# A change to a kernel

A Trainium2 kernel in raw Bass. Each change is traced through the code before it is run; then its result is given, and at the end why.

## The inputs

From the reference program:

~~~python
D_MODEL = 1024
BATCH = 1
SEQ = 256
DEPTH = 2
GDN_HEADS = 4
GDN_DK = 128
GDN_DV = 128
CONV_WIDTH = 4
GDN_CHUNK = 64
ATT_HEADS = 4
ATT_DH = 128
IDX_HEADS = 4
IDX_DH = 64
TOPK_MAX = 256
Q_BLOCK = 128
GLA_HEADS = 4
GLA_DK = D_MODEL // 2 // GLA_HEADS
GLA_DV = D_MODEL // GLA_HEADS
GLA_RANK = 16
GLA_TAU = 16.0
GLA_CHUNK = 64
N_GROUPS = 4
EXPERTS_PER_GROUP = 8
N_EXPERTS = N_GROUPS * EXPERTS_PER_GROUP
TOP_K_EXPERTS = 2
D_EXPERT = 512
MOE_BLOCK = 128
ROPE_THETA = 10000.0
EPS = 1e-6
GDN_QK = GDN_HEADS * GDN_DK
GDN_V = GDN_HEADS * GDN_DV
ATT_W = ATT_HEADS * ATT_DH
EVEN_SPLITS = [GDN_QK, GDN_QK, GDN_V, GDN_V, GDN_HEADS, GDN_HEADS,
               ATT_W, ATT_W, ATT_W, IDX_HEADS * IDX_DH, IDX_DH, IDX_HEADS]
EVEN_IN = int(sum(EVEN_SPLITS))
EVEN_MIX = GDN_V + ATT_W
ODD_SPLITS = [GLA_HEADS * GLA_DK, GLA_HEADS * GLA_DK, GLA_HEADS * GLA_DV,
              GLA_HEADS * GLA_DV, GLA_RANK]
ODD_IN = int(sum(ODD_SPLITS))
ODD_MIX = GLA_HEADS * GLA_DV
def setup_inputs(seed=0):
    out = dict(first_inputs(seed))
    for name, value in second_inputs(seed + 1).items():
        if name != "x":
            out[name + "_2"] = value
    return out
def setup_inputs(seed=0):
    import zlib
    import numpy as np
    out = dict(_drawn_inputs(seed))
    spreads = {}
    factors = {'norm_mix': 2.814,
     'gdn_dt_bias': 8.0,
     'gdn_out_norm': 6.363,
     'gla_b_gate2': 3.718,
     'gla_out_norm': 8.0,
     'router_group_b': 8.0,
     'router_exp_b': 5.638,
     'b_gate_2': 8.0,
     'b_forget_2': 64.0,
     'mla_q_norm_2': 8.0,
     'mla_kv_norm_2': 8.0,
     'conv_b_2': 5.904,
     'conv_ln_g_2': 7.117,
     'conv_ln_b_2': 8.0,
     'b_router_group_2': 8.0,
     'b_router_expert_2': 7.271}
    for name, (base, spread) in spreads.items():
        noise = np.random.default_rng([zlib.crc32(name.encode()), seed]).standard_normal(out[name].shape)
        drawn = base * np.exp(spread * noise) if base else spread * noise
        out[name] = jnp.asarray(drawn.astype(out[name].dtype))
    for name, factor in factors.items():
        out[name] = (out[name] * factor).astype(out[name].dtype)
    return out
~~~

## The kernel

This version passes the check below. Parts that the changes do not touch are left out, as marked.

~~~python
from contextlib import ExitStack
import concourse.bass as bass
import concourse.mybir as mybir
import numpy as np
ALU = mybir.AluOpType
ACT = mybir.ActivationFunctionType
F32 = mybir.dt.float32
I32 = mybir.dt.int32
U32 = mybir.dt.uint32
AX = mybir.AxisListType
P = 128
D = 1024
KD = D // P
S = 256
NT = S // P
H = 4
CH = 64
NCH = S // CH
# ... lines 19 to 23 left out
NR = 6
SLOT = 4096
# ... lines 26 to 34 left out
EARLY = ("ones", "small", "quarters", "inv", "c", "norm_mix0", "ada_b0")
# ... lines 36 to 88 left out
def rows(v):
# ... lines 90 to 121 left out
class Engine:
# ... lines 123 to 128 left out
    def skip(self, name, n=1):
        base, k = self.seen.setdefault(name, (0, 0))
        self.seen[name] = (base, k + n)
    def due(self, name, n=1):
        if self.loops:
            assert name in self.loops[-1][0] or n == 0, f"{name} in a loop"
        self.skip(name, n)
        return self.value(name)
    def enter(self, i, per, start=0):
# ... lines 138 to 142 left out
        self.loops.append((per, saved))
    def leave(self, passes):
        per, saved = self.loops.pop()
        for name, k in per.items():
# ... lines 147 to 150 left out
dve_step act_step
inputs_in constants_in moment_ready glr_ready x_ready scaled_ready unit_done lin_read silu_c ada_copied ada_columns ada_read
sq_ready sum_ready rstd_ready norm_ready root_ready var_ready
table_arg table_ready conv_done conv_silu rot_ready rope_ready dots_ready relu_ready keep_ready
logits_ready max_ready exp_ready probs_ready turned turned_read attn_ready attn_read
# ... lines 156 to 162 stand in the diff
starts_ready slots_ready sorted_done sorted_even sorted_odd gathered xg_ready silu_ready hid_ready hid_turned hidT_ready results_ready gated_ready gated_turned gatedT_ready sum_done
mla_norm sb_pre sb_soft sb_rev sb_prob
fox_gate fox_cum fox_row convg_ready gate_read
branch_read gts_read gts_ready fill_read
stored
""".split()
def build(nc, a, vec_at, vec_w, dense_at, out):
    ctx = ExitStack()
    with ctx:
        slab_words = NR * SLOT + vec_w + 2 * KD * S + 2 * S + 18517
        slab = ctx.enter_context(nc.sbuf_tensor("slab", [P, slab_words], F32))
        psum = ctx.enter_context(nc.psum_tensor("psum", [P, 8, 512], F32))
        sems = {n: ctx.enter_context(nc.semaphore(n)) for n in SIGNALS}
# ... lines 176 to 178 left out
        for s in range(NR):
            sems[f"slot{s}"] = ctx.enter_context(nc.semaphore(f"slot{s}"))
        def view(at, *dims):
            n = int(np.prod(dims))
            assert 0 <= at and at + n <= slab_words, (at, dims, slab_words)
            v = slab[:, at:at + n]
            if len(dims) == 2:
                v = v.rearrange("p (a b) -> p a b", a=dims[0])
            if len(dims) == 3:
                v = v.rearrange("p (a b c) -> p a b c", a=dims[0], b=dims[1])
            return v
        ring = view(0, NR, SLOT)
        VEC = NR * SLOT
# ... lines 192 to 200 left out
        def v(name, *dims):
            at, n = vec_at[name]
            return view(VEC + at, *(dims or (n,)))
        ident, ones = v("ident"), v("ones")
        small = v("small")
        EPS6, EPS5, ONE, LQ, ZERO = (small[:, j:j + 1] for j in range(5))
        def banks(b, n, *dims):
            r = psum[:, b:b + n, :].rearrange("p a b -> p (a b)")
            m = int(np.prod(dims))
            r = r[:, 0:m]
            if len(dims) == 2:
                r = r.rearrange("p (a b) -> p a b", a=dims[0])
            if len(dims) == 3:
                r = r.rearrange("p (a b c) -> p a b c", a=dims[0], b=dims[1])
            return r
# ... lines 216 to 219 left out
        mm = nc.tensor.matmul
        V, A = nc.vector, nc.scalar
# ... lines 222 to 250 left out
        def _(sp):
            early = max(sum(vec_at[n]) for n in EARLY)
            sp.dma_start(vec[:, 0:early], a["vec"][:, 0:early]).then_inc(sems["inputs_in"], 16)
            sp.dma_start(xT.rearrange("p k n -> p (k n)"), a["xT"]).then_inc(sems["inputs_in"], 16)
            at = [0, 0, [None] * NR]
            def fill(f, free):
# ... lines 257 to 259 left out
                src, n = f
                sp.dma_start(ring[:, s, 0:n], src[:, 0:n]).then_inc(sems[f"slot{s}"], 16)
# ... lines 262 to 279 left out
            for l in range(2):
                if l == 0:
                    phase(ada1, ADA_FREE, ADA_FIRST)
                    phase(even_fills[0:2], EVEN_FREE[0:2], 0)
                    sp.dma_start(vec[:, early:], a["vec"][:, early:]).then_inc(sems["constants_in"], 16)
# ... lines 285 to 311 left out
        def accumulate(out_ap, pairs):
            for n, (lhs, rhs) in enumerate(pairs):
                ins = mm(out_ap, lhs, rhs, start=(n == 0), stop=(n == len(pairs) - 1), skip_group_check=True)
            return ins
        class Units:
# ... lines 317 to 323 left out
            def bank(self):
# ... lines 325 to 329 left out
        def pe_features(u, s, src, c0, first=None, width=512):
# ... lines 331 to 339 left out
        def pe_tokens(u, s, src, c0, n, tile, k=KD):
# ... lines 341 to 343 left out
        def act_unit(q, b, dst, func=ACT.Copy, n=512, shape=None, **kw):
            q.e.wait_ge(sems["unit_done"], q.due("unit_done"))
            src = psum[:, b % 4, 0:n]
            if shape is not None:
                src = src.rearrange("p (a b) -> p a b", a=shape)
            return A.activation(dst, src, func, **kw).then_inc(sems["lin_read"], 1)
        NSQ = view(A0 + 3200, KD, S)
        def act_squares(q, dst, wait=True):
            for b in range(KD // 2):
# ... lines 353 to 355 left out
                A.activation(dst[:, c, :], xT[:, c, :], ACT.Square, scale=D ** -0.5).then_inc(sems["sq_ready"], 1)
            act_root_table(q)
        def pe_square_sum(q, sq, bank, mean=False):
            for k in range(KD):
                if k % 2 == 0:
                    q.e.wait_ge(sems["sq_ready"], q.due("sq_ready"))
# ... lines 362 to 364 left out
            ins.then_inc(sems["moment_ready"], 1)
        def act_root_table(q):
            A.activation(ROOT, ONE, ACT.Sqrt)
        def act_root(q, dst, src):
            q.e.wait_ge(sems["moment_ready"], q.due("moment_ready"))
            A.activation(dst, src, ACT.Sqrt, bias=EPS6).then_inc(sems["root_ready"], 1)
        def dve_norm(q, gain, dst, done):
            q.e.wait_ge(sems["root_ready"], q.due("root_ready"))
            q.skip("moment_ready")
            V.reciprocal(rstd[:, 0, :], rstd[:, 0, :]).then_inc(sems["dve_step"], 1)
            q.e.wait_ge(sems["dve_step"], q.due("dve_step"))
# ... lines 376 to 395 left out
        def act_ada_rows(q, j, bank):
            q.e.wait_ge(sems["unit_done"], q.due("unit_done"))
            A.activation(ada_rows[:, j % 2, :], psum[:, bank, :], ACT.Copy).then_inc(sems["ada_copied"], 1)
# ... lines 399 to 428 left out
        def dve_ada(q, l, steps, first, last):
            q.e.wait_ge(sems["ada_read"], q.due("ada_read", steps))
            V.tensor_tensor(modc[:, first:last], mod_raw[:, l, first:last], v(f"ada_b{l}")[:, first:last], ALU.add).then_inc(sems["dve_step"], 1)
            q.e.wait_ge(sems["dve_step"], q.due("dve_step"))
        def dve_coef(q, half, gain):
            V.scalar_tensor_tensor(out=coef, in0=modc[:, 24 * half + 8:24 * half + 16], scalar=1.0, in1=gain,
                                   op0=ALU.add, op1=ALU.mult).then_inc(sems["dve_step"], 1)
            q.e.wait_ge(sems["dve_step"], q.due("dve_step"))
# ... lines 437 to 452 left out
            V.tensor_tensor(w, w, along(gain, NG + E), ALU.mult).then_inc(sems["dve_step"], 1)
            q.e.wait_ge(sems["dve_step"], q.due("dve_step"))
            V.tensor_reduce(sums[:, 0, :], tmp.rearrange("p k n -> p n k"), AX.X, ALU.add)
            V.tensor_reduce(sums[:, 1, :], w.rearrange("p k n -> p n k"), AX.X, ALU.add).then_inc(sems["weights_pre"], 1)
        def pe_router_weights(q, at, bank):
            q.e.wait_ge(sems["weights_pre"], q.due("weights_pre"))
            mm(psum[:, bank, 0:72], ones, view(at + 288, 72), start=True, stop=True).then_inc(sems["weights_sum"], 1)
# ... lines 460 to 467 left out
        def pe_turn_tokens(q, m, b, turn_banks, rbank):
# ... lines 469 to 477 left out
            for k in (2 * b, 2 * b + 1):
                ins = mm(psum[0:NG + E, rbank, 0:S], w[:, k, :], xT[:, k, :], start=(k == 0), stop=(k == KD - 1),
                         skip_group_check=True)
# ... lines 481 to 486 left out
                ins.then_inc(sems["router_turned"], 1)
# ... lines 488 to 492 left out
        def dve_token_scales(q, m):
            q.e.wait_ge(sems["dve_step"], q.due("dve_step"))
            for t in range(NT):
                ins = V.bn_aggr(spread[:, t, :], stats[:, t].rearrange("p a b -> p (a b)"))
            ins.then_inc(sems["dve_step"], 1)
            q.e.wait_ge(sems["dve_step"], q.due("dve_step"))
            mean, var = spread[:, :, 0], spread[:, :, 1]
            if m < 2:
                V.tensor_tensor(power, mean, mean, ALU.mult).then_inc(sems["dve_step"], 1)
                q.e.wait_ge(sems["dve_step"], q.due("dve_step"))
# ... lines 503 to 508 left out
                ins.then_inc(sems["dve_step"], 1)
                q.e.wait_ge(sems["dve_step"], q.due("dve_step"))
                ins = V.scalar_tensor_tensor(out=nmean, in0=mean, scalar=-1.0, in1=invs, op0=ALU.mult, op1=ALU.mult)
            ins.then_inc(sems["scale_ready"], 1)
            q.e.wait_ge(sems["scale_ready"], q.due("scale_ready"))
        def act_token_scales(q, m, turn_banks, rbank):
            q.skip("x_ready", 4)
# ... lines 516 to 518 left out
            A.activation(raw[0:NG + E, :], psum[0:NG + E, rbank, 0:S], ACT.Copy).then_inc(sems["router_read"], 1)
            q.e.wait_ge(sems["spread_ready"], q.due("spread_ready"))
            A.activation(power, power, ACT.Sqrt, bias=EPS6 if m < 2 else EPS5).then_inc(sems["spread_root"], 1)
            q.e.wait_ge(sems["scale_ready"], q.due("scale_ready"))
            q.e.wait_ge(sems["tokens_turned"], q.due("tokens_turned", 4))
            for t in range(NT):
                for n in range(2):
                    ins = A.activation(xN[:, t, 512 * n:512 * n + 512].rearrange("p (a b) -> p a b", a=2),
# ... lines 527 to 544 stand in the diff
                            pe_router_weights(q, weights_at, turn_banks[2])
                        else:
                            pe_turn_tokens(q, m, n - 1, turn_banks, out_banks[0])
            pe_turn_tokens(q, m, 3, turn_banks, out_banks[0])
        def dve_residual(q, m, out_banks, turn_banks):
            gate0 = 16
            for b, bank in enumerate(out_banks):
                q.e.wait_ge(sems["unit_done"], q.due("unit_done"))
                if m < 2:
                    for j in range(2):
                        k = 2 * b + j
                        ins = V.scalar_tensor_tensor(out=xT[:, k, :], in0=psum[:, bank, S * j:S * j + S],
# ... lines 557 to 566 left out
            dve_token_stats(q, 3, turn_banks).then_inc(sems["dve_step"], 1)
            dve_token_scales(q, m)
        class Attention:
# ... lines 570 to 584 left out
                                       op0=ALU.mult, op1=op).then_inc(sems["dve_step"], 1)
                q.e.wait_ge(sems["dve_step"], q.due("dve_step"))
# ... lines 587 to 593 left out
            def dve_probs(self, q, t):
                q.e.wait_ge(sems["exp_ready"], q.due("exp_ready"))
                V.reciprocal(self.sums[:, t, :], self.sums[:, t, :]).then_inc(sems["dve_step"], 1)
                q.e.wait_ge(sems["dve_step"], q.due("dve_step"))
                V.tensor_tensor(self.lg[:, t], self.lg[:, t], along(self.sums[:, t, :], S), ALU.mult)\
                    .then_inc(sems["probs_ready"], 1)
            def pe_turn(self, q):
                turned = banks(self.turn, 3, H, 3, P)
# ... lines 602 to 606 left out
                ins.then_inc(sems["turned"], 1)
            def act_turned(self, q):
                q.e.wait_ge(sems["turned"], q.due("turned"))
                A.activation(self.pT, banks(self.turn, 3, H, 3, P), ACT.Copy).then_inc(sems["turned_read"], 1)
            def pe_values(self, q, v_of, out_of):
                q.e.wait_ge(sems["turned_read"], q.due("turned_read"))
                for j in range(H):
                    h = self.order[j]
                    o = out_of(h)
                    mm(o, v_of(h, 0), self.pT[:, j, 0:2, :].rearrange("p a b -> p (a b)"), start=True, stop=False,
                       skip_group_check=True)
# ... lines 618 to 626 left out
        zs = view(A0 + 6180, H, S)
        mix = view(A0 + 7204, KD, S)
        ada_rows = view(A0 + 7204, 2, 512)
        R0 = A0 + 9252
# ... lines 631 to 641 left out
            V.tensor_copy(tab_f, tab_pos).then_inc(sems["dve_step"], 1)
            q.e.wait_ge(sems["dve_step"], q.due("dve_step"))
            for j, pos in ((0, 0), (1, 0), (2, 1)):
                V.tensor_scalar(tab_r, tab_f[:, pos, :], inv[:, j:j + 1], None, ALU.mult).then_inc(sems["dve_step"], 1)
                q.e.wait_ge(sems["dve_step"], q.due("dve_step"))
                V.tensor_scalar(tab_k, tab_r, 1.0 / TWO_PI, ROUND, ALU.mult, ALU.add).then_inc(sems["dve_step"], 1)
                q.e.wait_ge(sems["dve_step"], q.due("dve_step"))
                V.tensor_scalar(tab_k, tab_k, ROUND, None, ALU.subtract).then_inc(sems["dve_step"], 1)
                q.e.wait_ge(sems["dve_step"], q.due("dve_step"))
                V.scalar_tensor_tensor(out=tab_r, in0=tab_k, scalar=-C1, in1=tab_r, op0=ALU.mult, op1=ALU.add).then_inc(sems["dve_step"], 1)
                q.e.wait_ge(sems["dve_step"], q.due("dve_step"))
                V.scalar_tensor_tensor(out=tab_r, in0=tab_k, scalar=-C2, in1=tab_r, op0=ALU.mult, op1=ALU.add).then_inc(sems["dve_step"], 1)
                q.e.wait_ge(sems["dve_step"], q.due("dve_step"))
                V.tensor_scalar(tab_arg[:, j, 0, :], tab_r, PI, -PI, ALU.min, ALU.max)
                V.tensor_scalar(tab_r, tab_r, np.pi / 2, None, ALU.add).then_inc(sems["dve_step"], 1)
                q.e.wait_ge(sems["dve_step"], q.due("dve_step"))
                V.tensor_scalar(tab_k, tab_r, PI, -TWO_PI, ALU.is_gt, ALU.mult).then_inc(sems["dve_step"], 1)
                q.e.wait_ge(sems["dve_step"], q.due("dve_step"))
                V.tensor_tensor(tab_r, tab_r, tab_k, ALU.add).then_inc(sems["dve_step"], 1)
                q.e.wait_ge(sems["dve_step"], q.due("dve_step"))
                ins = V.tensor_scalar(tab_arg[:, j, 1, :], tab_r, PI, -PI, ALU.min, ALU.max)
                if j < 2:
                    ins.then_inc(sems["dve_step"], 1)
                    q.e.wait_ge(sems["dve_step"], q.due("dve_step"))
# ... lines 666 to 740 left out
                    ins.then_inc(sems["dve_step"], 1)
                    q.e.wait_ge(sems["dve_step"], q.due("dve_step"))
# ... lines 743 to 764 left out
                V.tensor_tensor(x, x, over(c, n), ALU.mult).then_inc(sems["dve_step"], 1)
                q.e.wait_ge(sems["dve_step"], q.due("dve_step"))
                ins = V.tensor_tensor(x, x, t1[:, 0:n, :], ALU.add)
                if n > 1:
                    ins.then_inc(sems["dve_step"], 1)
                    q.e.wait_ge(sems["dve_step"], q.due("dve_step"))
# ... lines 771 to 790 left out
                    V.tensor_scalar(score, relu[:, n, :], w, None, ALU.mult).then_inc(sems["dve_step"], 1)
                    q.e.wait_ge(sems["dve_step"], q.due("dve_step"))
                else:
                    V.scalar_tensor_tensor(out=score, in0=relu[:, n, :], scalar=w, in1=score,
                                           op0=ALU.mult, op1=ALU.add).then_inc(sems["dve_step"], 1)
                    q.e.wait_ge(sems["dve_step"], q.due("dve_step"))
# ... lines 797 to 802 left out
                V.max(best, work).then_inc(sems["dve_step"], 1)
                q.e.wait_ge(sems["dve_step"], q.due("dve_step"))
                V.match_replace(work, best, work, TAKEN).then_inc(sems["dve_step"], 1)
                q.e.wait_ge(sems["dve_step"], q.due("dve_step"))
            V.tensor_scalar(keep[:, t, :], work, (NEG + TAKEN) / 2, OFF, ALU.is_gt, ALU.mult).then_inc(sems["dve_step"], 1)
            q.e.wait_ge(sems["dve_step"], q.due("dve_step"))
# ... lines 809 to 835 left out
                dve_keep(q, t).then_inc(sems["dve_step"], 1)
                q.e.wait_ge(sems["dve_step"], q.due("dve_step"))
# ... lines 838 to 848 left out
        osq = view(R0 + 3072, 2 * H, S)
# ... lines 850 to 864 left out
            A.activation(nsq, cv[:, 0:8, :], ACT.Square).then_inc(sems["sq_ready"], 1)
        def pe_delta_norm(q):
            q.e.wait_ge(sems["sq_ready"], q.due("sq_ready"))
# ... lines 868 to 880 left out
            q.e.wait_ge(sems["dve_step"], q.due("dve_step"))
            V.scalar_tensor_tensor(out=g2, in0=g1, scalar=-1.0, in1=g1, op0=ALU.mult, op1=ALU.max).then_inc(sems["dve_step"], 1)
            q.e.wait_ge(sems["dve_step"], q.due("dve_step"))
            V.tensor_scalar(g1, g1, 0.0, None, ALU.max).then_inc(sems["gate_pre"], 1)
        def act_gates(q):
            q.e.wait_ge(sems["gate_pre"], q.due("gate_pre"))
            A.activation(beta, beta, ACT.Sigmoid)
            A.activation(g3, g2, ACT.Exp, scale=-1.0).then_inc(sems["act_step"], 1)
# ... lines 889 to 893 left out
            V.tensor_tensor(g1, g1, g3, ALU.add).then_inc(sems["dve_step"], 1)
            q.e.wait_ge(sems["dve_step"], q.due("dve_step"))
# ... lines 896 to 1036 left out
        def dve_inverse(q):
# ... lines 1038 to 1045 left out
            V.tensor_tensor(Pt, over(ident, TH), Lt, ALU.subtract).then_inc(sems["tri_read"], 1)
# ... lines 1047 to 1070 left out
        def pe_delta_scan(q):
            q.e.wait_ge(sems["state_ready"], q.due("state_ready"))
            for c in range(NCH):
# ... lines 1074 to 1082 left out
                for h in range(H):
                    o = banks(4, 2, H, S)[:, h, CH * c:CH * c + CH]
                    mm(o, Sst[:, h, :], cv[:, h, CH * c:CH * c + CH], start=True, stop=False, skip_group_check=True)
                    ins = mm(o, vnew[:, h, :], decT[:, t * H + h, CH * par:CH * par + CH], start=False, stop=True,
                             skip_group_check=True)
# ... lines 1088 to 1096 left out
        def dve_delta_scan(q):
# ... lines 1098 to 1100 left out
            for c in range(NCH):
# ... lines 1102 to 1106 left out
                if c < NCH - 1:
                    q.e.wait_ge(sems["dstate_ready"], q.due("dstate_ready"))
                    q.e.wait_ge(sems["scan_out"], q.due("scan_out"))
                    for h in range(H):
                        ins = V.scalar_tensor_tensor(
                            out=Sst[:, h, :], in0=Sst[:, h, :], scalar=egrow[:, h, CH * c + CH - 1:CH * c + CH],
                            in1=psum[:, 1, P * h:P * h + P], op0=ALU.mult, op1=ALU.add)
                    ins.then_inc(sems["state_ready"], 1)
# ... lines 1115 to 1139 stand in the diff
            pe_rope(q)
            pe_sparse(q)
            q.e.wait_ge(sems["attn_read"], q.due("attn_read"))
# ... lines 1143 to 1150 stand in the diff
            act_sparse(q)
            act_mats(q)
            act_delta_ada(q)
            act_delta_out(q)
            q.skip("unit_done", 4)
        def dve_even(q):
            q.e.wait_ge(sems["constants_in"], q.due("constants_in", 16))
            q.skip("unit_done", 17 + sum(ADA_STEPS))
# ... lines 1159 to 1181 left out
        eq, ek, eb, ed = (view(A0 + 9472 + 1024 * j, H, S) for j in range(4))
# ... lines 1183 to 1186 left out
        gsq = view(A0, KD, S)
# ... lines 1188 to 1220 left out
        def pe_gla_fill(q, n):
# ... lines 1222 to 1224 left out
            if j == 0 and c >= 2:
                q.e.wait_ge(sems["fill_read"], q.due("fill_read"))
# ... lines 1227 to 1230 left out
        def act_gla_fill(q, c):
            q.e.wait_ge(sems["unit_done"], q.due("unit_done"))
            A.activation(gr[:, 2 * c:2 * c + 2, :], banks(c % 2, 1, 2, S), ACT.Silu).then_inc(sems["fill_read"], 1)
        def dve_gla_gates(q):
# ... lines 1235 to 1240 left out
            V.scalar_tensor_tensor(out=eq, in0=la, scalar=-1.0, in1=la, op0=ALU.mult, op1=ALU.max).then_inc(sems["exp_arg"], 1)
            q.e.wait_ge(sems["exp_done"], q.due("exp_done"))
            V.scalar_tensor_tensor(out=ek, in0=la, scalar=0.0, in1=eq, op0=ALU.min, op1=ALU.subtract).then_inc(sems["dve_step"], 1)
# ... lines 1244 to 1249 left out
            mid, last = c[:, :, CH // 2 - 1], c[:, :, CH - 1]
            cut = 80.0 * TAU
            V.tensor_tensor(eq.rearrange("p h (c i) -> p (h c) i", i=CH), c, along(mid, CH), ALU.subtract).then_inc(sems["dve_step"], 1)
            q.e.wait_ge(sems["dve_step"], q.due("dve_step"))
            V.tensor_tensor(ed.rearrange("p h (c i) -> p (h c) i", i=CH), c, along(last, CH), ALU.subtract)
            V.tensor_scalar(eq, eq, cut, -cut, ALU.min, ALU.max).then_inc(sems["dve_step"], 1)
            q.e.wait_ge(sems["dve_step"], q.due("dve_step"))
            V.tensor_copy(ebl, last).then_inc(sems["exp_arg"], 1)
        def act_gla_gates(q):
            q.e.wait_ge(sems["exp_arg"], q.due("exp_arg"))
            A.activation(eq, eq, ACT.Exp, scale=-1.0).then_inc(sems["act_step"], 1)
            q.e.wait_ge(sems["act_step"], q.due("act_step"))
            A.activation(eq, eq, ACT.Ln, bias=ONE).then_inc(sems["exp_done"], 1)
        def act_gla_gates2(q):
# ... lines 1264 to 1267 left out
            A.activation(ebl, ebl, ACT.Exp, scale=1.0 / TAU).then_inc(sems["act_step"], 1)
            q.e.wait_ge(sems["act_step"], q.due("act_step"))
            A.activation(eq, eq, ACT.Exp, scale=1.0 / TAU).then_inc(sems["exp_done"], 1)
# ... lines 1271 to 1297 left out
        def pe_gla_scan(q):
            q.e.wait_ge(sems["att_read"], q.due("att_read"))
            outs = banks(4, 4, 2 * H, S)
            for c in range(NCH):
# ... lines 1302 to 1308 left out
                for h in range(H):
                    for i in range(2):
                        o = outs[:, 2 * h + i, CH * c:CH * c + CH]
                        mm(o, gS[:, h, P * i:P * i + P], eb[:, h, CH * c:CH * c + CH], start=True, stop=False, skip_group_check=True)
                        ins = mm(o, gv[:, t, S * h + P * i:S * h + P * i + P], att[:, par, t * H + h, :], start=False, stop=True,
                                 skip_group_check=True)
                ins.then_inc(sems["scan_out"], 1)
                pe_gla_fill(q, c)
            pe_gla_fill(q, NCH)
        def dve_gla_scan(q):
            for c in range(NCH - 1):
                q.e.wait_ge(sems["dstate_ready"], q.due("dstate_ready"))
                q.e.wait_ge(sems["scan_out"], q.due("scan_out"))
                for h in range(H):
                    ins = V.scalar_tensor_tensor(out=gS[:, h, :], in0=gS[:, h, :], scalar=ebl[:, NCH * h + c:NCH * h + c + 1],
                                                 in1=psum[:, 2 + h // 2, S * (h % 2):S * (h % 2) + S], op0=ALU.mult, op1=ALU.add)
                ins.then_inc(sems["state_ready"], 1)
            q.skip("dstate_ready")
            q.skip("scan_out")
# ... lines 1328 to 1373 stand in the diff
            act_gla_out(q)
            q.skip("unit_done", 4)
        def dve_gla(q):
            q.skip("unit_done", 13)
            dve_gla_gates(q)
            dve_gla_qk(q)
            q.skip("lin_read", 4)
# ... lines 1381 to 1385 left out
            dve_router_weights2(q, 1, GLA_TURN[2])
            dve_residual(q, 1, GLA_OUT, GLA_TURN)
# ... lines 1388 to 1426 left out
        def pe_ranks(q, rbank):
            q.e.wait_ge(sems["route_done"], q.due("route_done"))
            mm(psum[:, rbank, 128:192], v("cum"), chosen.rearrange("p a b -> p (a b)"), start=True, stop=False,
               skip_group_check=True)
            mm(psum[:, rbank, 160:224], ones, over(chosen[:, 0, :], NT), start=False, stop=False, skip_group_check=True)
            mm(psum[:, rbank, 192:224], ones, chosen[:, 1, :], start=False, stop=True, skip_group_check=True)\
                .then_inc(sems["ranks_ready"], 1)
        def dve_route(q, m, rbank):
# ... lines 1435 to 1475 left out
            V.tensor_tensor(rank, psum[:, rbank, 128:192].rearrange("p (t e) -> p t e", t=NT), chosen, ALU.mult).then_inc(sems["dve_step"], 1)
# ... lines 1477 to 1480 left out
            ins.then_inc(sems["place_ready"], 1)
            q.e.wait_ge(sems["place_ready"], q.due("place_ready"))
            V.tensor_reduce(most, counts, AX.X, ALU.max)
            V.tensor_tensor_scan(starts_f, ones[:, 0:E], counts, 0.0, ALU.mult, ALU.add).then_inc(sems["dve_step"], 1)
# ... lines 1485 to 1503 left out
        def dve_route2(q):
# ... lines 1505 to 1519 left out
            V.reciprocal(den, den).then_inc(sems["dve_step"], 1)
# ... lines 1521 to 1530 left out
        def pe_clear(which):
            for b in which:
                mm(psum[:, b, :], v("zeros"), v("causal"), start=True, stop=False, skip_group_check=True)
        def pe_gather(q):
            for k in range(KD):
# ... lines 1536 to 1542 stand in the diff
                if k >= 2:
                    read = "sorted_odd" if k % 2 else "sorted_even"
                    q.e.wait_ge(sems[read], q.due(read))
                accumulate(psum[:, 2 + k % 2, :],
                           [(xN[:, t, P * k:P * k + P], order[:, 0, t, :]) for t in range(NT)])\
# ... lines 1548 to 1550 left out
        def act_sort(q, m):
            gain, shift = gains(m)
            for k in range(0, KD, 2):
                q.e.wait_ge(sems["sorted_done"], q.due("sorted_done", 1 + (k > 0)))
                A.activation(xs[:, k, 0:2 * S], psum[:, 2, :], ACT.Identity, scale=gain[:, k:k + 1], bias=shift[:, k:k + 1])\
                    .then_inc(sems["sorted_even"], 1)
            q.skip("sorted_done")
# ... lines 1558 to 1573 left out
        def pe_pair(q, kind, first, sort):
# ... lines 1575 to 1609 left out
            for half in range(2):
                for f in range(fc):
                    for e in range(2):
                        row = f if kind == 1 else 2 * e + f
                        ins = mm(psum[CAP * e:CAP * e + CAP, 2 + half, :], hidT[:, f, CAP * e:CAP * e + CAP],
                                 sl(down[e], 4)[:, row, 512 * half:512 * half + 512], start=(f == 0), stop=(f == fc - 1),
                                 skip_group_check=True)
            ins.then_inc(sems["unit_done"], 1)
            q.e.wait_ge(sems["gated_ready"], q.due("gated_ready"))
            for t in range(NT):
                ins = nc.tensor.transpose(psum[:, 1, P * t:P * t + P], gated[:, t].rearrange("p a b -> p (a b)"), ident)
            ins.then_inc(sems["gated_turned"], 1)
# ... lines 1622 to 1633 stand in the diff
        def window(e, at):
            first = e.value_load(starts[0:1, at:at + 1] if isinstance(at, int) else starts[0:1, bass.ds(at, 1)],
                                 min_val=0, max_val=2 * S)
            return xs[:, :, bass.ds(first, CAP)]
        def act_pair(q, kind, ahead, sort=None):
# ... lines 1639 to 1641 left out
            if sort is not None:
# ... lines 1643 to 1645 left out
            if ahead is not None:
# ... lines 1647 to 1673 left out
        def pe_experts(q, kind, passes):
            n = PAIRS[kind]
            per = {f"slot{(q.slot + j) % NR}": 16 for j in range(NR)}
# ... lines 1677 to 1685 left out
        def pe_finish(q, m):
# ... lines 1687 to 1698 left out
            q.e.wait_ge(sems["scale_ready"], q.due("scale_ready"))
# ... lines 1700 to 1712 left out
        def dve_finish(q, m):
# ... lines 1714 to 1732 left out
            scale, centre = psum[:, 4, 0:S], psum[:, 4, S:2 * S]
# ... lines 1734 to 1738 left out
            else:
                for b in range(4):
                    x = xT[:, 2 * b:2 * b + 2, :]
                    V.tensor_tensor(x, x, over(scale, 2), ALU.mult).then_inc(sems["dve_step"], 1)
# ... lines 1743 to 1785 left out
        def pe_over(pe, m, src, fc, gates_turned, results_read):
            with pe.If(pe.value_load(flags[0:1, m:m + 1]) > CAP):
                pe.wait_ge(sems["gatedT_ready"], gates_turned)
                pe.wait_ge(sems["results_ready"], results_read)
                mm(psum[:, 0, 0:P], v("zeros"), ident, start=True, stop=True).then_inc(over_sem(m, "used"), 1)
# ... lines 1791 to 1843 left out
        def pool_over(pool, m, w, fc):
            group = 2 if fc == 4 else 4
            pool.wait_ge(sems["starts_ready"], m + 1)
            with pool.If(pool.value_load(flags[0:1, m:m + 1]) > CAP):
                with pool.Fori(0, E // group) as i:
                    for g in range(group):
                        for f in range(fc):
                            pool.wait_ge(over_sem(m, "used"), i * (group * fc) + (g * fc + f + 1))
                            for j in range(2):
                                if fc == 4:
                                    src = w[i, 2 * j + g].rearrange("p (k n) -> p k n", k=KD)[:, :, P * f:P * f + P]
                                else:
                                    src = w[i, 3 * (g // 2) + g % 2].rearrange("p (k n) -> p k n", k=KD)[:, :, 256 * j + P * f:256 * j + P * f + P]
# ... lines 1857 to 1875 stand in the diff
            if m >= 2:
                q.e.wait_ge(sems["norm_ready"], q.due("norm_ready", KD))
            pe_over(q.e, m, src, 4 if kind == 1 else 2, q.value("gatedT_ready") + 1, q.value("results_ready") + 2)
            pe_finish(q, m)
        def act_moe(q, m, kind, turn_banks, rbank):
            act_token_scales(q, m, turn_banks, rbank)
# ... lines 1882 to 1928 left out
        def pe_mix2_in(q, l):
# ... lines 1930 to 1947 left out
            q.e.wait_ge(sems["sq_ready"], q.due("sq_ready"))
            accumulate(psum[:, 7, 0:S], [(ones, mla_sq[:, k, :]) for k in range(2)])
            mm(psum[:, 7, S:2 * S], ones, mla_sq[:, 2, :], start=True, stop=True).then_inc(sems["sum_ready"], 1)
# ... lines 1951 to 1978 left out
        def act_mix2_in(q):
# ... lines 1980 to 1985 left out
            A.activation(mla_sq[:, 2, :], psum[:, 3, 0:S], ACT.Square).then_inc(sems["sq_ready"], 1)
# ... lines 1987 to 1994 left out
            A.activation(stat[:, 1, :], psum[:, 7, S:2 * S], ACT.Ln, bias=EPS5, scale=1.0 / 128).then_inc(sems["act_step"], 1)
            q.e.wait_ge(sems["act_step"], q.due("act_step"))
            A.activation(stat, stat, ACT.Exp, scale=-0.5, bias=ZERO).then_inc(sems["rstd_ready"], 1)
# ... lines 1998 to 2025 left out
        def pe_fill_read(q):
            q.e.wait_ge(sems["fill_read"], q.due("fill_read", q.unread))
            q.unread = 0
        def act_fill(q, l, n, bank):
# ... lines 2030 to 2036 left out
            ins.then_inc(sems["fill_read"], 1)
# ... lines 2038 to 2071 left out
        def pe_sums(q, src, sq, n, bank):
            q.e.wait_ge(sems["sq_ready"], q.due("sq_ready"))
            accumulate(psum[:, bank, S:2 * S], [(ones, src[:, k, :]) for k in range(n)])
            accumulate(psum[:, bank, 0:S], [(ones, sq[:, k, :]) for k in range(n)]).then_inc(sems["moment_ready"], 1)
        def dve_variance(q, n, total, squares):
            q.e.wait_ge(sems["moment_ready"], q.due("moment_ready"))
# ... lines 2078 to 2082 left out
        def act_deviation(q):
            q.e.wait_ge(sems["var_ready"], q.due("var_ready"))
            A.activation(stat[:, 1, :], stat[:, 1, :], ACT.Sqrt, bias=EPS5).then_inc(sems["root_ready"], 1)
        def dve_centre(q, x, n):
            V.tensor_tensor(x, x, over(stat[:, 0, :], n), ALU.subtract).then_inc(sems["dve_step"], 1)
            q.e.wait_ge(sems["dve_step"], q.due("dve_step"))
            q.e.wait_ge(sems["root_ready"], q.due("root_ready"))
            V.reciprocal(stat[:, 1, :], stat[:, 1, :]).then_inc(sems["dve_step"], 1)
# ... lines 2091 to 2231 left out
        def pe_merge(q, l):
            q.e.wait_ge(sems["branch_read"], q.due("branch_read"))
            late = [slot(q), slot(q)]
# ... lines 2235 to 2329 left out
        def _(pe):
# ... lines 2331 to 2348 left out
        def _(act):
# ... lines 2350 to 2372 left out
        def _(dve):
# ... lines 2374 to 2396 left out
        def _(pool):
# ... lines 2398 to 2438 left out
def kernel(**inputs):
# ... lines 2440 to 2443 left out
    vec_at, at = {}, 0
# ... lines 2445 to 2464 left out
~~~

## The check

Each version is built for the chip and then run in the instruction-level simulator with its race detector on. The run must end, and the outputs must be finite and agree with the reference within bounds. A version can fail by a data race, a semaphore race, a deadlock, NaN or inf, wrong values, a read of memory that it has not written, or a refusal by the build. The simulator fills memory that was never written with NaN and refuses most reads of bytes that still belong to an earlier tile. The race detector takes semaphore waits and drains, with what follows from them, as order. Queue order serves between TensorE's matmuls and transposes, except in the row-tile case below; on another engine it does not order a compute instruction's write after an earlier compute instruction's read, whatever the distance. It also counts as data races, when nothing orders them, two engines on one PSUM bank and 32-partition quadrant, reads included; two matmuls from different row tiles of one tiling mode into one bank and quadrant; and two Pool instructions in which different Q7 cores both read or both write the same 16 partitions, the cores being counted from each operand's start partition. A wait on an engine's compute instruction covers its earlier compute instructions. Most reads of SBUF or PSUM bytes last written under another tensor's name are refused, padding included.

## Change 1, to the kernel above

~~~diff
--- before.py
+++ after.py
@@ -156,7 +156,7 @@
 norms_read gates_ready gate_pre cums_ready decay_pre decay_ready qk_ready qkn_ready
 mats_ready scales_ready tri_ready tri_read kv_ready kv_read
 state_ready wstate_ready vnew_ready dstate_ready scan_out
-mix_ready
+mix_ready heads_squared heads_scaled heads_spread
 exp_arg exp_done gq_ready att_ready att_read
 weights_pre weights_sum weights_ready spread_ready spread_root scale_ready rows_ready rows_read
 router_ready router_read router_turned route_pre route_exp route_done tokens_turned tokens_ready ranks_ready place_ready
@@ -527,18 +527,22 @@
                                        banks(turn_banks[2 * n], 2, 2, 512)[:, :, S * t:S * t + S], ACT.Identity,
                                        scale=invs[:, t:t + 1], bias=nmean[:, t:t + 1] if m >= 2 else ZERO)
             ins.then_inc(sems["tokens_ready"], 1)
-        def pe_out(q, m, src, early, late, out_banks, turn_banks, weights_at):
+        def pe_out(q, m, src, early, late, out_banks, turn_banks, weights_at, scales=None):
             w = [slot(q), slot(q)]
             for part in (early, late):
                 if part is late:
                     q.e.wait_ge(sems["mix_ready"], q.due("mix_ready"))
                 for n, b in enumerate(out_banks):
+                    if part is early and n == 2 and m == 1:
+                        q.e.wait_ge(sems["fill_read"], q.due("fill_read", 2))
                     for j in range(2):
                         c0 = P * (2 * (n % 2) + j)
                         for k in part:
                             ins = mm(psum[:, b, S * j:S * j + S], sl(w[n // 2], KD)[:, k, c0:c0 + P], src[:, k, :],
                                      start=(part is early and j == 0 and k == early[0]),
                                      stop=(part is late and j == 1 and k == late[-1]), skip_group_check=True)
+                    if part is early and n == 0 and scales is not None:
+                        pe_head_rows(q, scales)
                     if part is late:
                         ins.then_inc(sems["unit_done"], 1)
                         if n == 0:
@@ -1115,25 +1119,35 @@
             q.skip("dstate_ready")
             q.skip("scan_out")
             q.skip("state_ready", NCH - 1)
+        def pe_head_sums(q, sq, per):
+            q.e.wait_ge(sems["heads_squared"], q.due("heads_squared"))
+            for i in range(per):
+                for h in range(H):
+                    ins = mm(psum[32 * h:32 * h + 32, 2, 0:S], ones[:, 0:32], sq[:, per * h + i, :],
+                             start=(i == 0), stop=(i == per - 1), skip_group_check=True)
+            ins.then_inc(sems["moment_ready"], 1)
+        def pe_head_rows(q, scales):
+            q.e.wait_ge(sems["heads_scaled"], q.due("heads_scaled"))
+            for h in range(H):
+                ins = mm(banks(2, 2, H, S)[:, h, :], ident[:, 32 * h:32 * h + 1].broadcast_to([P, P]), scales, start=True, stop=True)
+            ins.then_inc(sems["heads_spread"], 1)
+        def dve_head_scales(q, scales):
+            q.e.wait_ge(sems["root_ready"], q.due("root_ready"))
+            q.skip("moment_ready")
+            V.reciprocal(scales, scales).then_inc(sems["heads_scaled"], 1)
         def act_delta_out(q):
             q.e.wait_ge(sems["scan_out"], q.due("scan_out", NCH))
-            A.activation(osq[:, 0:H, :], banks(4, 2, H, S), ACT.Square, scale=P ** -0.5).then_inc(sems["sq_ready"], 1)
+            A.activation(osq[:, 0:H, :], banks(4, 2, H, S), ACT.Square, scale=P ** -0.5).then_inc(sems["heads_squared"], 1)
             act_root_table(q)
-            act_root(q, osq[:, H:, :], banks(2, 2, H, S))
-        def pe_delta_out(q):
-            q.e.wait_ge(sems["sq_ready"], q.due("sq_ready"))
-            for j in range(2):
-                ins = mm(psum[:, 2 + j, :], ones, osq[:, 2 * j:2 * j + 2, :].rearrange("p a b -> p (a b)"), start=True, stop=True)
-            ins.then_inc(sems["moment_ready"], 1)
+            act_root(q, osq[:, H, :], psum[:, 2, 0:S])
         def dve_delta_out(q):
-            q.e.wait_ge(sems["root_ready"], q.due("root_ready"))
-            q.skip("moment_ready")
-            V.reciprocal(osq[:, H:, :], osq[:, H:, :]).then_inc(sems["dve_step"], 1)
-            q.e.wait_ge(sems["dve_step"], q.due("dve_step"))
-            V.tensor_tensor(mix[:, 0:H, :], banks(4, 2, H, S), osq[:, H:, :], ALU.mult).then_inc(sems["dve_step"], 1)
-            q.e.wait_ge(sems["dve_step"], q.due("dve_step"))
-            V.scalar_tensor_tensor(out=mix[:, 0:H, :], in0=mix[:, 0:H, :], scalar=v("gdn_norm"), in1=zs,
-                                   op0=ALU.mult, op1=ALU.mult).then_inc(sems["mix_ready"], 1)
+            q.e.wait_ge(sems["heads_squared"], q.due("heads_squared"))
+            V.scalar_tensor_tensor(out=mix[:, 0:H, :], in0=banks(4, 2, H, S), scalar=v("gdn_norm"), in1=zs,
+                                   op0=ALU.mult, op1=ALU.mult).then_inc(sems["dve_step"], 1)
+            dve_head_scales(q, osq[:, H, :])
+            q.e.wait_ge(sems["dve_step"], q.due("dve_step"))
+            q.e.wait_ge(sems["heads_spread"], q.due("heads_spread"))
+            V.tensor_tensor(mix[:, 0:H, :], mix[:, 0:H, :], banks(2, 2, H, S), ALU.mult).then_inc(sems["mix_ready"], 1)
         EVEN_OUT, EVEN_TURN = (7, 6, 0, 1), (2, 3, 4, 5)
         def pe_even(q):
             pe_even_in(q)
@@ -1143,8 +1157,8 @@
             pe_qk(q)
             pe_inverse(q)
             pe_delta_scan(q)
-            pe_delta_out(q)
-            pe_out(q, 0, mix, range(H, KD), range(H), EVEN_OUT, EVEN_TURN, R0)
+            pe_head_sums(q, osq, 1)
+            pe_out(q, 0, mix, range(H, KD), range(H), EVEN_OUT, EVEN_TURN, R0, osq[:, H, :])
         def act_even(q):
             q.e.wait_ge(sems["constants_in"], q.due("constants_in", 16))
             act_even_in(q)
@@ -1328,46 +1342,46 @@
         def act_gla_out(q):
             act_gla_fill(q, 0)
             q.e.wait_ge(sems["scan_out"], q.due("scan_out", NCH))
-            A.activation(gsq, banks(4, 4, 2 * H, S), ACT.Square, scale=S ** -0.5).then_inc(sems["sq_ready"], 1)
+            A.activation(gsq, banks(4, 4, 2 * H, S), ACT.Square, scale=S ** -0.5).then_inc(sems["heads_squared"], 1)
             act_gla_fill(q, 1)
             act_root_table(q)
-            act_root(q, eq, banks(2, 2, H, S))
+            act_root(q, eq[:, 0, :], psum[:, 2, 0:S])
             for h in range(2, H):
                 act_gla_fill(q, h)
             q.skip("fill_read", H)
         def pe_gla_out(q):
-            q.e.wait_ge(sems["sq_ready"], q.due("sq_ready"))
-            for h in range(H):
-                ins = accumulate(banks(2, 2, H, S)[:, h, :], [(ones, gsq[:, 2 * h + i, :]) for i in range(2)])
-            ins.then_inc(sems["moment_ready"], 1)
+            pe_head_sums(q, gsq, 2)
             for n in range(NCH + 1, 2 * H):
                 pe_gla_fill(q, n)
+                if n == NCH + 1:
+                    pe_head_rows(q, eq[:, 0, :])
         def dve_gla_out(q):
-            q.e.wait_ge(sems["root_ready"], q.due("root_ready"))
-            q.skip("moment_ready")
-            V.reciprocal(eq, eq).then_inc(sems["dve_step"], 1)
-            q.e.wait_ge(sems["dve_step"], q.due("dve_step"))
+            q.e.wait_ge(sems["heads_squared"], q.due("heads_squared"))
             m = gmix.rearrange("p (h i) s -> p h i s", i=2)
             r = gr.rearrange("p (h i) s -> p h i s", i=2)
             o = banks(4, 4, 2 * H, S).rearrange("p (h i) s -> p h i s", i=2)
-            V.tensor_tensor(m[:, :, 0, :], o[:, :, 0, :], eq, ALU.mult)
-            V.tensor_tensor(m[:, :, 1, :], o[:, :, 1, :], eq, ALU.mult).then_inc(sems["dve_step"], 1)
-            q.e.wait_ge(sems["dve_step"], q.due("dve_step"))
+            rows = banks(2, 2, H, S)
             for h in (0, 2):
                 q.e.wait_ge(sems["fill_read"], q.due("fill_read", 2))
                 for i in range(2):
-                    x = m[:, h:h + 2, i, :]
-                    ins = V.scalar_tensor_tensor(out=x, in0=x, scalar=v("gla_norm")[:, i:i + 1], in1=r[:, h:h + 2, i, :],
-                                                 op0=ALU.mult, op1=ALU.mult)
+                    ins = V.scalar_tensor_tensor(out=m[:, h:h + 2, i, :], in0=o[:, h:h + 2, i, :], scalar=v("gla_norm")[:, i:i + 1],
+                                                 in1=r[:, h:h + 2, i, :], op0=ALU.mult, op1=ALU.mult)
+                ins.then_inc(sems["dve_step"], 1)
+                if h == 0:
+                    dve_head_scales(q, eq[:, 0, :])
+                q.e.wait_ge(sems["dve_step"], q.due("dve_step"))
+                if h == 0:
+                    q.e.wait_ge(sems["heads_spread"], q.due("heads_spread"))
+                for i in range(2):
+                    ins = V.tensor_tensor(m[:, h:h + 2, i, :], m[:, h:h + 2, i, :], rows[:, h:h + 2, :], ALU.mult)
                 ins.then_inc(sems["mix_ready"], 1)
-        GLA_OUT, GLA_TURN = (2, 3, 4, 5), (0, 1, 6, 7)
+        GLA_OUT, GLA_TURN = (4, 5, 0, 1), (2, 3, 6, 7)
         def pe_gla(q):
             pe_gla_in(q)
             pe_gla_att(q)
             pe_gla_scan(q)
             pe_gla_out(q)
             q.e.wait_ge(sems["mix_ready"], q.due("mix_ready"))
-            q.e.wait_ge(sems["fill_read"], q.due("fill_read", 2))
             pe_out(q, 1, gmix, range(H), range(H, KD), GLA_OUT, GLA_TURN, A0)
         def act_gla(q):
             act_gla_in(q)
@@ -1536,7 +1550,8 @@
                 ins = accumulate(banks(2, 2, KD, P)[:, k, :],
                                  [(xN[:, t, P * k:P * k + P], place[:, t].rearrange("p a b -> p (a b)"))
                                   for t in range(NT)])
-            ins.then_inc(sems["gathered"], 1)
+                if k % 4 == 3:
+                    ins.then_inc(sems["gathered"], 1)
         def pe_sort(q):
             q.e.wait_ge(sems["slots_ready"], q.due("slots_ready"))
             for k in range(KD):
@@ -1622,12 +1637,13 @@
         def act_gathered(q, m):
             gain, shift = gains(m)
             q.e.wait_ge(sems["gathered"], q.due("gathered"))
+            q.skip("gathered")
             for k in range(KD // 2):
                 ins = A.activation(xg[:, k, :], banks(2, 1, 4, P)[:, k, :], ACT.Identity, scale=gain[:, k:k + 1], bias=shift[:, k:k + 1])
             ins.then_inc(sems["xg_ready"], 1)
         def dve_gathered(q, m):
             gain, shift = gains(m)
-            q.e.wait_ge(sems["gathered"], q.due("gathered"))
+            q.e.wait_ge(sems["gathered"], q.due("gathered", 2))
             for k in range(KD // 2, KD):
                 ins = V.tensor_scalar(xg[:, k, :], banks(3, 1, 4, P)[:, k - 4, :], gain[:, k:k + 1], shift[:, k:k + 1], ALU.mult, ALU.add)
             ins.then_inc(sems["xg_ready"], 1)
@@ -1857,19 +1873,30 @@
                                 pool.dma_start(over_w13[:, j], src).then_inc(over_sem(m, "loaded"), 16)
                             down, row = (4 + g, f) if fc == 4 else (3 * (g // 2) + 2, 2 * (g % 2) + f)
                             pool.dma_start(over_w2, w[i, down, :, D * row:D * row + D]).then_inc(over_sem(m, "loaded"), 16)
+        def pe_warm(bank, n):
+            for _ in range(n):
+                mm(psum[:, bank, :], ident, view(VEC + vec_at["cum64"][0], 512), start=True, stop=True, skip_group_check=True)
+        CLEARS = (((6,), (4, 5), (), (7,)), ((4, 5), (6, 7), (), ()), ((), (4, 5), (6, 7), ()))
         def pe_moe(q, m, src, kind, rbank):
-            q.skip("scale_ready")
-            pe_ranks(q, rbank)
-            q.e.wait_ge(sems["tokens_ready"], q.due("tokens_ready"))
-            q.e.wait_ge(sems["place_ready"], q.due("place_ready"))
-            pe_gather(q)
-            pe_clear((4, 5, 6, 7))
+            at_once, turned, ranked, last = CLEARS[min(m, 2)]
+            if m < 2:
+                q.skip("scale_ready")
+            pe_clear(at_once)
             if m >= 2:
+                q.e.wait_ge(sems["scale_ready"], q.due("scale_ready"))
                 for n in range(2):
                     for t in range(NT):
                         col = spread[:, t, 0:1] if n == 0 else invs[:, t:t + 1]
                         ins = mm(psum[:, 1, S * n + P * t:S * n + P * t + P], col.broadcast_to([P, P]), ident, start=True, stop=True)
                 ins.then_inc(sems["rows_ready"], 1)
+            pe_warm((1, 3, 3)[min(m, 2)], 3)
+            q.e.wait_ge(sems["tokens_ready"], q.due("tokens_ready"))
+            pe_clear(turned)
+            pe_ranks(q, rbank)
+            pe_clear(ranked)
+            q.e.wait_ge(sems["place_ready"], q.due("place_ready"))
+            pe_gather(q)
+            pe_clear(last)
             q.e.wait_ge(sems["xg_ready"], q.due("xg_ready", 2))
             pe_experts(q, kind, PASSES[kind])
             q.e.wait_ge(sems["starts_ready"], q.due("starts_ready"))
~~~

### Trace

1. Hunks in order.
 - SIGNALS gains `heads_squared heads_scaled heads_spread`.
 - `pe_out` gains `scales`, a `fill_read` wait at early n == 2 for m == 1, and `pe_head_rows` after early n == 0.
 - New `pe_head_sums` (bank 2, one 32-partition strip per head), `pe_head_rows` (banks 2, 3) and `dve_head_scales`. `act_delta_out` and `dve_delta_out` are rewritten on `osq`, `mix`, `zs`, and `pe_even` calls the new pieces.
 - `act_gla_out`, `pe_gla_out` and `dve_gla_out` are rewritten likewise on `gsq`, `eq[:, 0, :]`, `gmix`, `gr`. `GLA_OUT, GLA_TURN` become (4,5,0,1), (2,3,6,7). The `fill_read` wait leaves `pe_gla`.
 - `gathered` is incremented at k = 3 and k = 7; ACT waits for one, DVE for two.
 - `pe_moe` is reordered with `pe_warm` and `CLEARS`.

2. Head sums. For h = 0..3 the output starts at partitions 0, 32, 64, 96 of bank 2, columns 0:256. With per = 1 each quadrant gets one start/stop matmul. With per = 2, i = 0 starts all four quadrants and i = 1 adds. Does the start of h = 1 wipe the bits of h = 0? The Trainium skill's PSUM page makes the zero region bank × written quadrants, so each head keeps its own. Every partition of `psum[:, 2, 0:S]` is written before `act_root` reads it.

3. Head rows. `ident[:, 32*h:32*h+1].broadcast_to([P, P])` as stationary gives out[m, n] = scales[32h, n], the reciprocal root of head h. Heads 0, 1 go to bank 2 and heads 2, 3 to bank 3. Nothing accumulates afterwards, so a second start in a bank does no harm. The PE waits `heads_scaled`, which follows `root_ready`, so ACT has finished reading bank 2.

4. Even block on DVE. `heads_squared` is raised after ACT's read of banks 4, 5, so the two engines do not meet there. `zs` appears nowhere in the changed code as an output. The first product raises `dve_step`; the reciprocal touches `osq[:, H, :]`; then `dve_step` and `heads_spread` are waited for before `mix` is reread. `mix[:, 0:4]` shares its 1024 words with `ada_rows`. Could a PE read of `ada_rows` still be pending? `act_delta_ada` precedes `act_delta_out` on ACT, but the lines that show its waits are left out; no fault can be shown there.

5. Even `pe_out`. Early passes write banks 7, 6, 0, 1, with head rows in banks 2, 3 after bank 7. The late part waits `mix_ready`, raised after DVE's read of banks 2, 3. The chain squares, sums, root, reciprocal, rows, product, late part has no cycle.

6. GLA progress. The PE issues fills 0..3 in the scan, fill 4 after it, head sums, fill 5, head rows, fills 6 and 7. ACT does fill 0, squares, fill 1, root, fills 2 and 3. DVE waits `heads_squared`, then two `fill_read` (c = 0, 1), does its product, waits root and takes the reciprocal. Fill 6 needs the read of c = 1, which already came before the root. Is there a deadlock at head rows? Everything that `heads_scaled` needs precedes fill 6, so the chain moves.

7. GLA output banks. Head h of `o` lies in bank 4 + h. The first `mix_ready` means heads 0 and 1 are done, so early writes to banks 4, 5 are free. Banks 0, 1 come after `q.due("fill_read", 2)`, the reads of c = 2, 3. DVE still reads banks 6, 7 and 3 for h = 2, none of them an early output. Late work waits the second `mix_ready`. This closes cleanly.

8. Gather. k = 0..3 fills bank 2 and raises 1; k = 4..7 fills bank 3 and raises 2. ACT reads bank 2 at 1 and skips one; DVE reads bank 3 at 2. The counts agree across both engines.

9. `pe_moe` at m = 0. `at_once` is (6,) and the warm bank is 1; the output banks are 7, 6, 0, 1 and the turn banks 2, 3, 4, 5. Banks 6 and 1 are outputs already taken into `xT` by the residual. The router bank is `out_banks[0]` = 7, cleared last, after `place_ready`. Banks 4, 5 are cleared after `tokens_ready`. This row matches its banks.

10. `pe_moe` at m = 1. `CLEARS[1]` is `((4, 5), (6, 7), (), ())` and `(1, 3, 3)[1]` is 3. The branch `if m < 2` only does `q.skip("scale_ready")`, which is no wait. Next come `pe_clear((4, 5))` and `pe_warm(3, 3)`, three 512-column matmuls with start=True into bank 3. Only after that comes `q.e.wait_ge(sems["tokens_ready"], ...)`.

11. Who is using bank 3 then? `pe_out` and `dve_residual` get `GLA_TURN` = (2, 3, 6, 7). In `act_token_scales`, n = 0 reads `banks(turn_banks[2 * n], 2, 2, 512)`, that is banks 2 and 3, for t = 0 and t = 1; n = 1 reads banks 6, 7. These reads finish at `tokens_ready`. DVE's token statistics also take `turn_banks`. Could the end of `pe_turn_tokens` order the PE after those reads? ACT waits `tokens_turned` four times before reading, which the PE supplies, so ACT's reads come after the PE's last turn; the signal back is `tokens_ready`, waited for only after the warm matmuls. The PE can therefore overwrite bank 3 in all four quadrants before or during ACT's read. PE queue order says nothing about ACT.

12. Bank 4 at m = 1. `pe_out` passes `out_banks[0]`, now 4, as router bank to `pe_turn_tokens`, whose matmul writes `psum[0:NG + E, rbank, 0:S]`. `pe_clear((4, 5))` writes all of bank 4 without a wait for `route_done`. The lines that turn and read the logits are left out, and so is the `rbank` argument at the call, but this looks like a second clash. Under the old `GLA_OUT` (2,3,4,5) and turn banks (0,1,6,7), banks 3, 4, 5 would have been free; under the new tuples they are not.

13. m >= 2. `scale_ready` is waited for before the rows matmuls, banks 4, 5 are cleared after `tokens_ready`, and banks 6, 7 after ranks. The warm bank is 3; the turn banks there are left out.

14. Weighing. The head-scale rewrite and the gather split hold. At m = 1 the PE writes bank 3 while ACT's reads of that bank are ordered only by a later `tokens_ready`; the unordered pair exists on every schedule. The skill's PSUM page says any two engines on one bank and quadrant collide. The race detector should report this before wrong values are compared. The forecast is a data race, on PSUM bank 3 or on bank 4 just before it.

Verdict before the run: it fails with a data race (chance of passing: 5 in 100).

### Result

The version failed with a data race.

~~~text
PsumBankConflict: PSUM bank conflict (core 0): DVE READ(psum) and the earlier PE WRITE(psum) both use PSUM bank 4, partitions 0-31, and nothing orders them: the earlier instruction is PE instruction #2365 and engine DVE is only synchronized with PE instructions through #2364.
Prior Instruction I-2380 :  PE Matmult out=[dt.float32@psum_set+2048:[[4096, 128], [1, 512]]] in=[dt.float32@slab_set+26313:[[53173, 128], [1, 512]], dt.float32@slab_set+27337:[[53173, 128], [1, 128]]] start_tensor_calc=True stop_tensor_calc=False tile_size=(128, 128) tile_position=(0, 0) 
Current Instruction I-7312 : DVE TensorScalarPtr wait:S[router_turned]>=2 out=[dt.float32@slab_set+46208:[[53173, 128], [1, 36]]] in=[dt.float32@psum_set+2304:[[4096, 128], [1, 36]], dt.float32@slab_set+34900:[[53173, 128], [1, 1]], dt.float32@slab_set+34908:[[53173, 128], [1, 36]]] op0=AluOpType.mult reverse0=False op1=AluOpType.add reverse1=False apply_transpose=False is_tensor_scalar_addr=False is_scalar_tensor_tensor=True is_tensor_tensor_scan=False negate_second_output=False 
~~~

## Trying a fix

Step 12 found it: PE's `pe_clear((4, 5))` writes words 2048 to 2559, while DVE, behind `router_turned`>=2, reads bank 4 at word 2304. `CLEARS[1]` must clear router bank 4 last, as row 0 clears 7, with only 5 at once; step 11's warm bank 3 must become bank 1.

~~~diff
--- before.py
+++ after.py
@@ -1877,5 +1877,5 @@
             for _ in range(n):
                 mm(psum[:, bank, :], ident, view(VEC + vec_at["cum64"][0], 512), start=True, stop=True, skip_group_check=True)
-        CLEARS = (((6,), (4, 5), (), (7,)), ((4, 5), (6, 7), (), ()), ((), (4, 5), (6, 7), ()))
+        CLEARS = (((6,), (4, 5), (), (7,)), ((5,), (6, 7), (), (4,)), ((), (4, 5), (6, 7), ()))
         def pe_moe(q, m, src, kind, rbank):
             at_once, turned, ranked, last = CLEARS[min(m, 2)]
@@ -1890,5 +1890,5 @@
                         ins = mm(psum[:, 1, S * n + P * t:S * n + P * t + P], col.broadcast_to([P, P]), ident, start=True, stop=True)
                 ins.then_inc(sems["rows_ready"], 1)
-            pe_warm((1, 3, 3)[min(m, 2)], 3)
+            pe_warm((1, 1, 3)[min(m, 2)], 3)
             q.e.wait_ge(sems["tokens_ready"], q.due("tokens_ready"))
             pe_clear(turned)
~~~

Banks 5 and 1 are outputs that the residual has read before the last turn; 6 and 7 wait for `tokens_ready`, and 4 is cleared after `place_ready`, when the ranks have been read. Row 1 then has the form of row 0. No semaphore count or space changes. The remaining risk is a hidden fault at m >= 2, whose turn banks are left out, or in left-out readers of bank 4. Passing is likely. Chance of passing: 86 in 100.

The patched version passed the check.

The run confirms that the patched version passes, though it was not run on a chip. The patch cures the bank 4 fault by real order; the bank 1 hunk was not tested alone. It gives up only the early clear of bank 4 at m = 1, which now follows the gather. That the residual's reads of banks 5 and 1 precede the last turn rests on left-out lines of `pe_turn_tokens`.

## Why change 1 failed

The Trainium skill's PSUM page gives the deciding rule: two engines must not access one bank and quadrant at once, whatever the columns. Before the change, `pe_clear((4, 5, 6, 7))` stood after the `place_ready` wait and the gather, and the router's bank was 2. A chip would be harmed: `zeros` can overwrite the logits before the read, or the accesses can raise PSUM_COLLISION and return wrong data.

The trace in hindsight. The forecast was right. Step 12 reached the reported cause. Step 14 still ranked bank 3 first, with bank 4 as the alternative; the message names bank 4.

Step 12 is false in one point: under the new tuples bank 5 is still free, since it is an output bank and neither the router bank nor a turn bank, and the patched version still clears it at once. Step 11 is loose in one: ACT waits once, for four increments of `tokens_turned`. Neither changes the forecast.

Step 12 rested on left-out lines for the read of the logits and for the `rbank` argument; the result settles the read, since DVE takes 36 columns from bank 4. The bank 3 clash of steps 10 and 11 follows from printed lines if `act_moe` is given `GLA_TURN`, as `pe_out` and `dve_residual` are; its call is left out. `pe_warm` on bank 3 then stands before the `tokens_ready` wait while ACT reads banks 2 and 3. It was not run on its own, and the patched version does not have it. Step 4's doubt about `ada_rows` was left open, and the patched version keeps those lines.

To carry over. When PSUM bank roles are renumbered and clears or filler matmuls are moved ahead of a wait in the same change, list for each layer which bank still holds unread data, the router's bank included, and name the wait that follows its last read.
